# A change to a kernel

A Trainium2 kernel in raw Bass. Each change is traced through the code before it is run; then its result is given, and at the end why.

## The inputs

From the reference program:

~~~python
D_MODEL = 1024
BATCH = 1
SEQ = 1024
DEPTH = 1
DEC_BATCH = 1
DEC_SEQ = 512
PAST_LEN = 128
D_MIX = D_MODEL
HEAD_DIM = 64
CONV_W = 3 * D_MIX // 8
FOURIER_W = D_MIX // 4
SGU_W = D_MIX - CONV_W - FOURIER_W
CONV_HEADS = CONV_W // HEAD_DIM
FOURIER_GROUPS = FOURIER_W // HEAD_DIM
SGU_HEADS = SGU_W // HEAD_DIM
CONV_K = 3
CHUNK = 128
IN_W = 3 * CONV_W + FOURIER_W + 2 * SGU_W
SPLITS = (CONV_W, 2 * CONV_W, 3 * CONV_W, 3 * CONV_W + FOURIER_W, 3 * CONV_W + FOURIER_W + SGU_W)
N_EXPERTS = 16
CAPACITY_FACTOR = 2
D_EXPERT = D_MODEL
N_MOD = 6
EPS = 1e-6
kernel_name = 'hybrid_parallel_conv_fourier_sgu_ec_moe_encoder'
_drawn_inputs = setup_inputs
def setup_inputs(seed: int = 0) -> dict:
    key = jax.random.key(seed)
    ks = jax.random.split(key, 24)
    nrm = jax.random.normal
    f32 = jnp.float32
    return {
        'x_prompt': nrm(ks[0], (BATCH, SEQ, D_MODEL), f32),
        'x_sample': nrm(ks[1], (DEC_BATCH, DEC_SEQ, D_MODEL), f32),
        'c_prompt': nrm(ks[2], (BATCH, D_MODEL), f32),
        'c_sample': nrm(ks[3], (DEC_BATCH, D_MODEL), f32),
        'w_ada': nrm(ks[4], (DEPTH, D_MODEL, N_MOD * D_MODEL), f32) * (0.5 * D_MODEL ** -0.5),
        'b_ada': nrm(ks[5], (DEPTH, N_MOD * D_MODEL), f32) * 0.02,
        'g_mix': 1.0 + 0.02 * nrm(ks[6], (DEPTH, D_MODEL), f32),
        'w_in': nrm(ks[7], (DEPTH, D_MODEL, IN_W), f32) * D_MODEL ** -0.5,
        'conv_w': nrm(ks[8], (DEPTH, CONV_K, CONV_W), f32) * CONV_K ** -0.5,
        'g_sgu': 1.0 + 0.02 * nrm(ks[9], (DEPTH, SGU_W), f32),
        'w_spatial': nrm(ks[10], (DEPTH, SGU_HEADS, CHUNK, CHUNK), f32) * CHUNK ** -0.5,
        'b_spatial': 1.0 + 0.02 * nrm(ks[11], (DEPTH, SGU_HEADS, CHUNK), f32),
        'g_grp': 1.0 + 0.02 * nrm(ks[12], (DEPTH, D_MIX), f32),
        'w_out': nrm(ks[13], (DEPTH, D_MIX, D_MODEL), f32) * D_MIX ** -0.5,
        'g_ffn': 1.0 + 0.02 * nrm(ks[14], (DEPTH, D_MODEL), f32),
        'w_router': nrm(ks[15], (DEPTH, D_MODEL, N_EXPERTS), f32) * D_MODEL ** -0.5,
        'w_gate': nrm(ks[16], (DEPTH, N_EXPERTS, D_MODEL, D_EXPERT), f32) * D_MODEL ** -0.5,
        'w_up': nrm(ks[17], (DEPTH, N_EXPERTS, D_MODEL, D_EXPERT), f32) * D_MODEL ** -0.5,
        'w_down': nrm(ks[18], (DEPTH, N_EXPERTS, D_EXPERT, D_MODEL), f32) * D_EXPERT ** -0.5,
        'g_final': 1.0 + 0.02 * nrm(ks[19], (D_MODEL,), f32),
    }
def setup_inputs(seed=0):
    import zlib
    import numpy as np
    out = dict(_drawn_inputs(seed))
    spreads = {}
    factors = {'g_mix': 5.952,
     'g_sgu': 8.0,
     'b_spatial': 8.0,
     'g_grp': 8.0,
     'g_ffn': 8.0,
     'g_final': 2.829}
    for name, (base, spread) in spreads.items():
        noise = np.random.default_rng([zlib.crc32(name.encode()), seed]).standard_normal(out[name].shape)
        drawn = base * np.exp(spread * noise) if base else spread * noise
        out[name] = __import__('jax').numpy.asarray(drawn.astype(out[name].dtype))
    for name, factor in factors.items():
        out[name] = (out[name] * factor).astype(out[name].dtype)
    return out
~~~

## The kernel

This version passes the check below. Parts that the changes do not touch are left out, as marked.

~~~python
import numpy as np
import concourse.bass as bass
from concourse import mybir
P = 128
D = 1024
KB = D // P
W = (1024, 512)
BASE = (0, W[0])
TOK = sum(W)
NT = TOK // P
GT = 4
GW = GT * P
NG = tuple(w // GW for w in W)
TL = tuple(w // P for w in W)
T0 = (0, TL[0])
# ... lines 16 to 18 left out
COL = {"zb": 0, "zc": CONV_W, "za": 2 * CONV_W, "zf": 3 * CONV_W, "zu": 3 * CONV_W + FOUR_W,
       "zv": 3 * CONV_W + FOUR_W + SGU_W}
EPS = 1e-6
NE = 16
# ... lines 23 to 27 left out
RS, SR = 3, 4
# ... lines 29 to 35 left out
F32, F32R, U32 = mybir.dt.float32, mybir.dt.float32r, mybir.dt.uint32
ACT = mybir.ActivationFunctionType
# ... lines 38 to 54 stand in the diff
    out, blocks, ada = [], 0, 0
    for name in order:
        step = (name[:-1], int(name[-1]))
        out.append(step)
        if step[0] in COL:
            blocks += 1
# ... lines 61 to 65 left out
def weight_stream():
    out = []
    for s in range(2):
        for kind, i in z_steps(s):
            if kind == "ada":
                out.append(("ada", i))
            elif kind in COL:
                out.append(("wi", s, kind, i))
# ... lines 74 to 81 stand in the diff
def bank_events():
    events = []
# ... lines 84 to 87 left out
    def job(*key):
        opened(*key)
        filled(*key)
# ... lines 91 to 94 left out
        for half in range(2):
# ... lines 96 to 102 left out
    for kind, i in FIRST:
# ... lines 104 to 106 left out
    for kind, i in FIRST:
# ... lines 108 to 111 left out
    for kind, i in FIRST:
        filled(kind, 0, i, 0)
    x_blocks(0, 1, 6, 8)
    for kind, i in FIRST:
        filled(kind, 0, i, 1)
    for s in range(2):
        for n, (kind, i) in enumerate(z_steps(s)):
# ... lines 119 to 141 left out
            for what, t in ROUTER.get(n, ()) if s else ():
# ... lines 143 to 146 left out
                if what == "logits":
                    job("lg", 0, t)
            if s and n == AFF_STEP:
                for g in range(NG[0]):
                    job("aff", 0, g)
        for name in ("even", "odd"):
            for fb in range(2):
# ... lines 154 to 160 stand in the diff
            if t >= 3:
                job("lt", s, t - 3)
            if s and t == IDX_TILE:
                job("idx", 0)
            for k in NORMS:
                for h in range(2):
# ... lines 167 to 172 stand in the diff
                job("lg", s, t - 2)
        if s == 0:
# ... lines 175 to 191 left out
def drainer_of(key):
# ... lines 193 to 195 left out
    if name == "ssq":
        return "dve_sums"
    if name in ("hT", "h2T"):
        return "act" if key[3] % 2 == 0 else "dve"
    if name == "ab":
# ... lines 201 to 207 stand in the diff
    home, before, user, now_open, left = {}, {}, {}, set(), {b: -1 for b in range(8)}
    last_ada = max(n for n, (what, key) in enumerate(events) if key in ADA_HALF)
    for n, (what, key) in enumerate(events):
# ... lines 211 to 238 left out
def encoder_kernel(nc, a, y_p, y_s):
    K = 1024
# ... lines 241 to 243 left out
    def pair(name, offsets, shape, dt=F32):
        return [at(f"{name}{s}", offsets[s] * K, shape(W[s]), dt) for s in range(2)]
# ... lines 246 to 253 left out
    wo = at("wo", 96 * K, [KB, 2, D], F32R)
    xg = pair("xg", (128, 0), lambda w: [w // GW, GT, D])
# ... lines 256 to 264 stand in the diff
    ada_w = at("ada_w", 0, [2, 2, GT, D])
    v = pair("v", (156, 162), lambda w: [w // P, SGU_W])
    AB = pair("AB", (168, 168), lambda w: [w // (2 * P), 2, 2, 2, P])
    SQ = [pair(f"SQ{k}_", o, lambda w: [w]) for k, o in enumerate(((164, 166), (176, 172), (156, 162)))]
    sqt = [pair(f"sqt{k}_", o, lambda w: [w]) for k, o in enumerate(((160, 164), (180, 174), (160, 164)))]
# ... lines 270 to 273 left out
    shf_b = at("shf_b", 168 * K, [D])
    gsf_b = at("gsf_b", 172 * K, [D])
# ... lines 276 to 278 left out
    x2 = at("x2", 72 * K, [2, D])
    h2 = at("h2", 80 * K, [GT, D])
# ... lines 281 to 307 left out
    def small(name, shape, dt=F32):
        t = at(name, top[0], shape, dt)
        n = 4
        for x in shape:
            n *= x
        top[0] += (n + 31) // 32 * 32
        return t
# ... lines 315 to 320 stand in the diff
    gsm = small("gsm", [2, 2, 2, 2])
    ssx = small("ssx", [NT])
    rsx = small("rsx", [NT])
    ssv = small("ssv", [NT])
    rsy = small("rsy", [NT, 3])
    ss2 = small("ss2", [NT])
    rs2 = small("rs2", [NT])
# ... lines 328 to 335 left out
    rowg = small("rowg", [2, NE], U32)
    halfrow = small("halfrow", [1])
# ... lines 338 to 340 left out
    icur = small("icur", [2], U32)
# ... lines 342 to 351 left out
    def sems(*names):
        return [sem(n) for n in names]
# ... lines 354 to 357 left out
    home, before = bank_plan(events)
# ... lines 359 to 367 left out
    def wait_filled(eng, *key):
        eng.wait_ge(bank_filled, index[key] + 1)
    def wait_drained(eng, *key):
        eng.wait_ge(drained[drainer[key]], nth[key])
    def bank(*key):
        return ps[:, home[key], :]
# ... lines 374 to 409 left out
    rows_in, small_in, wsp_in, bsp_in = sems("rows_in", "small_in", "wsp_in", "bsp_in")
    brow_in, brow_zero = sems("brow_in", "brow_zero")
    ada_in = [sem(f"ada_in{i}") for i in range(2 * KB)]
    x_in = [sem(f"x_in{i}") for i in range(3)]
    gtm_in, ffn_in, gtf_in = sems("gtm_in", "ffn_in", "gtf_in")
# ... lines 415 to 418 left out
    gfin_in, fin_in, fin_out = sem("gfin_in"), [sem(f"fin_in{i}") for i in range(NT)], sem("fin_out")
    xe_in, scattered = sems("xe_in", "scattered")
    sp_tick, pool_tick = sems("sp_tick", "pool_tick")
    dve_step, act_step = sems("dve_step", "act_step")
# ... lines 423 to 432 stand in the diff
    t_filled, t_hi, t_lo = sems("t_filled", "t_hi", "t_lo")
# ... lines 434 to 440 stand in the diff
    x_of = (a["x_prompt"][0], a["x_sample"][0])
    seq_of = [0] * TL[0] + [1] * TL[1]
    def x_rows(tt):
        s = seq_of[tt]
        return x_of[s][P * (tt - T0[s]):P * (tt - T0[s] + 1), :]
# ... lines 446 to 461 left out
    with nc.Block() as block:
        @block.sync
        def _(sp):
# ... lines 465 to 470 left out
            def load_stream(n):
# ... lines 472 to 489 left out
                elif c[0] == "wi":
                    col = COL[c[2]] + P * c[3]
# ... lines 492 to 520 left out
            for s in range(2):
# ... lines 522 to 530 left out
                wait_filled(sp, "ssq", s, 1)
                sp.dma_start(gsf_b[:, :], mod_d[s:s + 1, 4 * D:5 * D].to_broadcast([P, D])).then_inc(ffn_in, 16)
# ... lines 533 to 542 left out
                for t in range(TL[s]):
                    tt = T0[s] + t
                    if s == 0 and t == GT:
# ... lines 546 to 552 stand in the diff
                    sp.dma_start(acc_d[P * tt:P * (tt + 1), :], x2[:, tt % 2, :]).then_inc(x2_out[tt % 2], 16)
                    sp.dma_start(h2_d[P * tt:P * (tt + 1), :], h2[:, tt % GT, :]).then_inc(h2_out[tt % GT], 16)
# ... lines 555 to 577 left out
            for tt in range(NT):
                sp.wait_ge(fin_ready, tt + 1)
                sp.dma_start(out_rows(tt), fin[tt][:, :]).then_inc(fin_out, 16)
            sp.wait_ge(fin_out, 16 * NT)
            sp.wait_ge(rows_out, 32)
# ... lines 583 to 588 stand in the diff
            pool.wait_ge(brow_zero, 2)
            for s in range(2):
# ... lines 591 to 606 left out
            def gather(e, copies):
                pool.tensor_copy(icur[:, :], rowg[:, :, bass.ds(e, 1)].rearrange("p a b -> p (a b)")
                                 ).then_inc(idx_cur, 1)
                pool.wait_ge(idx_cur, copies)
                pool.sem_inc(pool_tick, 1)
                pool.indirect_dma_start(xe[:, 0, :], None, h2_d, bass.IndirectOffsetOnAxis(ap=icur[:, 0:1], axis=0)
                                        ).then_inc(xe_in, 16)
                pool.indirect_dma_start(xe[:, 1, 0:D // 2], None, h2_half,
                                        bass.IndirectOffsetOnAxis(ap=icur[:, 1:2], axis=0)).then_inc(xe_in, 16)
            def scatter(e, copies):
                pool.tensor_copy(iscat[:, :], rowid[:, :, bass.ds(e, 1)].rearrange("p a b -> p (a b)")
                                 ).then_inc(idx_cur, 1)
                pool.wait_ge(idx_cur, copies)
                pool.wait_ge(ye_ready, e * 3 + 3)
                pool.sem_inc(pool_tick, 1)
                pool.indirect_dma_start(acc_d, bass.IndirectOffsetOnAxis(ap=iscat[:, 0:1], axis=0), ye[:, 0, :],
                                        None, compute_op=ALU.add).then_inc(scattered, 16)
                pool.indirect_dma_start(acc_d, bass.IndirectOffsetOnAxis(ap=iscat[0:CAP_S, 1:2], axis=0),
                                        ye[0:CAP_S, 1, :], None, compute_op=ALU.add).then_inc(scattered, 16)
                pool.wait_ge(scattered, e * 32 + 32)
                pool.nop().then_inc(ye_free, 1)
            pool.wait_ge(routed, 3)
            wait_filled(pool, "out", 1, TL[1] - 1, 1, 1)
            for i in range(GT):
                pool.wait_ge(h2_out[i], 16 * TL[0] // GT)
            pool.tensor_copy(icur[:, 0:1], rowg[:, 0, 0:1]).then_inc(idx_cur, 1)
# ... lines 633 to 655 stand in the diff
                                    bass.IndirectOffsetOnAxis(ap=iscat[0:CAP_S, 1:2], axis=0)).then_inc(accg_in, 16)
            pool.wait_ge(fin_out, 16 * NT)
# ... lines 658 to 664 left out
        def _(act):
            n_step, n_split = [0], [0]
            def step(ins):
                ins.then_inc(act_step, 1)
                n_step[0] += 1
            def after_step():
                act.wait_ge(act_step, n_step[0])
            def drain(ins, *key):
                assert drainer[key] == "act"
                ins.then_inc(drained["act"], 1)
            def split_hi(c):
                n = raw_n[c]
# ... lines 677 to 682 stand in the diff
                        wait_filled(act, "ssq", 0, 2)
                else:
# ... lines 685 to 687 left out
                act.activation(dst, wraw[:, n % RS, :], ACT.Copy).then_inc(ws_hi, 1)
# ... lines 689 to 715 left out
            def hT_drains(s, g, pairs):
                act.wait_ge(gsm_ready, 2 if pairs.stop <= 2 else 4)
                cols = slice(GW * g, GW * (g + 1))
                for i in pairs:
# ... lines 720 to 724 left out
                    step(act.activation(tmp, bank("hT", s, g, 2 * i), ACT.Identity, bias=shift_of(s, 2 * i),
                                        scale=scale_of(s, 2 * i)))
# ... lines 727 to 738 left out
            def squares(s, k, blocks):
                for b in blocks:
                    n = b - BLOCKS[k][0]
                    if n or k == 0:
                        act.wait_ge(sq_added, 5 * s + {(2, 1): 0, (2, 2): 1, (0, 0): 2, (0, 1): 2, (0, 2): 3, (1, 1): 4}[k, n])
                    act.activation((sqt if n else SQ)[k][s][:, :], Y[s][:, b, :], ACT.Square).then_inc(sq_done, 1)
# ... lines 745 to 748 left out
            def mixers(s):
# ... lines 750 to 753 left out
                for g in range(NG[s]):
                    cols = slice(GW * g, GW * (g + 1))
                    for kind, i in FIRST:
                        wait_filled(act, kind, s, i, g)
                        drain(act.activation(zfT[s][:, i, cols], bank(kind, s, i, g), ACT.Copy), kind, s, i, g)
                for n, (kind, i) in enumerate(z_steps(s)):
                    if kind in COL:
                        split_ahead(("wi", s, kind, i))
                    if (kind, i) == ("zc", 0):
                        act.wait_ge(var_v, s + 1)
                        r = ssv[:, T0[s]:T0[s] + TL[s]]
                        act.activation(r, r, ACT.Sqrt).then_inc(std_v, 1)
# ... lines 766 to 768 left out
                    for g in range(NG[s]):
                        cols = slice(GW * g, GW * (g + 1))
# ... lines 771 to 778 stand in the diff
                                act.wait_ge(x2_out[0], 16 * TL[0] // 2)
                                act.wait_ge(x2_out[1], 16 * TL[0] // 2)
                            drain(act.activation(Y[s][:, 5 + i, cols], bank("zu", s, i, g), ACT.Gelu_apprx_tanh),
                                  "zu", s, i, g)
                        if kind == "zv":
                            m = NG[s] * i + g
                            wait_filled(act, "zv", s, i, g)
                            if m >= 2:
# ... lines 787 to 792 stand in the diff
                        for c in range(TL[s] // 2):
                            wait_filled(act, "ab", s, c, 0)
                            drain(act.activation(AB[s][:, c, 1, :, :, :].rearrange("p a b c -> p (a b c)"),
                                                 bank("ab", s, c, 0), ACT.Copy), "ab", s, c, 0)
                    if (kind, i) == ("zb", 0):
                        wait_drained(act, "sv", s, 2, NG[s] - 1)
                        squares(s, 2, BLOCKS[2])
                    if (kind, i) == ("za", 1):
                        wait_drained(act, "zb", s, 0, NG[s] - 1)
# ... lines 802 to 804 left out
                    if (kind, i) == ("za", 2):
                        wait_drained(act, "zb", s, 1, NG[s] - 1)
# ... lines 807 to 809 left out
            def y_split_hi(s, blocks):
                for b in blocks:
                    act.activation(Yhl[s][:, :, b, 0, :], Y[s][:, b, :].rearrange("p (g n) -> p g n", n=GW), ACT.Copy,
                                   scale=VT[:, V_GGRP + b:V_GGRP + b + 1]).then_inc(y_hi, 1)
            def mixers_end(s):
                half = W[s] // 2
                def w_out_hi(n):
                    if s == 0:
                        split_next(n)
# ... lines 819 to 825 stand in the diff
                    for i in range(2):
                        act.wait_ge(mod_out[i], 32 * N_ADA // 2)
                for fb in range(2):
                    wait_filled(act, "even", s, fb)
                    drain(act.activation(Y[s][:, 3 + fb, half:2 * half].rearrange("p (k q) -> p q k", q=2),
                                         bank("even", s, fb)[:, 0:half].rearrange("p (q k) -> p q k", q=2), ACT.Copy),
                          "even", s, fb)
                w_out_hi(3)
                for fb in range(2):
# ... lines 835 to 842 stand in the diff
                wait_h2t_free(act, s, t)
                drain(act.activation(h2T[:, 0:GT, :].rearrange("p b n -> p (b n)"), bank("h2T", s, t, 0), ACT.Copy),
                      "h2T", s, t, 0)
            def lg_drain(s, t):
                wait_filled(act, "lg", s, t)
# ... lines 848 to 853 stand in the diff
                        h2T_drain(s, t - 2)
                    for h in range(2):
                        wait_filled(act, "out", s, t, NORMS[0], h)
# ... lines 857 to 861 left out
                        drain(act.activation(x2[:, tt % 2, GW * h:GW * (h + 1)], bank("out", s, t, NORMS[0], h), ACT.Copy,
                                             scale=rsy[:, tt, NORMS[0]:NORMS[0] + 1]), "out", s, t, NORMS[0], h)
# ... lines 864 to 872 left out
                    act.wait_ge(x2_ready, tt + 1)
                    if t >= GT:
# ... lines 875 to 882 stand in the diff
                        split_next(2)
                if s:
# ... lines 885 to 977 left out
        def _(pe):
# ... lines 979 to 1047 left out
            def w_in_block(s, kind, i):
# ... lines 1049 to 1051 left out
                for k in range(KB):
                    cols = slice(P * k, P * (k + 1))
# ... lines 1054 to 1103 left out
            def square_sums(s, k):
                pe.wait_ge(sq_added, 5 * s + {2: 2, 0: 4, 1: 5}[k])
                pe.wait_ge(ones_set, 1)
                out = open_bank("ssq", s, k)
                for t in range(TL[s]):
                    ins = pe.matmul(out[:, t:t + 1], SQ[k][s][:, P * t:P * (t + 1)], ones[:, :], start=True, stop=True)
                fill(ins, "ssq", s, k)
# ... lines 1111 to 1142 left out
            def w_out_tile(s, t):
                tile = slice(P * (t % GT), P * (t % GT + 1))
                for k in NORMS:
                    blocks = BLOCKS[k]
                    out = [open_bank("out", s, t, k, h) for h in range(2)]
                    if t == 0:
                        pe.wait_ge(y_lo, KB * s + (6, 8, 3)[k])
                        if s == 0:
                            pe.wait_ge(ws_lo, max(split_n["wo", b] for b in blocks) + 1)
                    for b in blocks:
                        for y, w in ((0, 0), (0, 1), (1, 0)):
                            for h in range(2):
                                last = b == blocks[-1] and y == 1
                                ins = mm(out[h], Yhl[s][:, t // GT, b, y, tile], wo[:, b, w, GW * h:GW * (h + 1)],
# ... lines 1157 to 1165 stand in the diff
                        tr = pe.transpose(out[:, P * b:P * (b + 1)], h2[:, t % GT, col:col + P], ident[:, :])
                    fill(tr, "h2T", s, t, half)
            def router_logits(s, t):
                out = open_bank("lg", s, t)
# ... lines 1170 to 1176 left out
            def router_tokens(s, t):
                out = open_bank("lt", s, t)
                wait_drained(pe, "lg", s, t)
# ... lines 1180 to 1222 left out
            z_first(0, 1, 2)
            z_first(0, 1, 3)
# ... lines 1225 to 1231 stand in the diff
                    if t >= 3:
                        router_tokens(s, t - 3)
                    if s and t == IDX_TILE:
# ... lines 1235 to 1255 left out
            def tokens(e):
                pe.wait_ge(xe_in, e * 32 + 32)
                for k in range(4):
                    for i in range(2):
                        cols = slice(P * (k + 4 * i), P * (k + 4 * i + 1))
# ... lines 1261 to 1320 left out
        def _(dve):
            n_step, n_split = [0], [0]
            def step(ins):
                ins.then_inc(dve_step, 1)
                n_step[0] += 1
            def after_step():
                dve.wait_ge(dve_step, n_step[0])
            def drain(ins, *key):
                ins.then_inc(drained[drainer[key]], 1)
# ... lines 1330 to 1344 left out
            for j in (2, 3):
                after_step()
                ins = dve.tensor_tensor(sel[:, :], sel[:, :], ident[:, 32 * j:32 * j + NE], ALU.add)
# ... lines 1348 to 1350 left out
            def ada_drain(n):
                cols = stage_r[:, n % 2, :]
# ... lines 1353 to 1356 left out
            def x_norm(s, g):
# ... lines 1358 to 1364 left out
                for t in range(GT):
                    x = xg[s][:, g, t, :]
                    dve.tensor_scalar(x, x, rsx[:, tt + t:tt + t + 1], None, ALU.mult).then_inc(xn_ready, 1)
            def hT_drains(s, g, pairs):
                cols = slice(GW * g, GW * (g + 1))
                for i in pairs:
# ... lines 1371 to 1373 left out
                    dve.tensor_scalar(tmp, bank("hT", s, g, b), scale_of(s, b), shift_of(s, b),
                                      ALU.mult, ALU.add).then_inc(ht_mod, 1)
                    wait_drained(dve, "hT", s, g, b - 1)
                    dve.tensor_tensor(hT[s][:, 1, b - 1, cols], ht_a[s][n % 2][:, :],
                                      hT[s][:, 0, b - 1, cols].bitcast(F32), ALU.subtract).then_inc(hT_lo, 1)
                    dve.wait_ge(hT_hi, n + 1)
                    drain(dve.tensor_tensor(hT[s][:, 1, b, cols], tmp, hT[s][:, 0, b, cols].bitcast(F32),
# ... lines 1381 to 1392 stand in the diff
                for t in range(TL[s]):
                    if t:
                        after_step()
                    step(dve.tensor_tensor_reduce(vjunk[s][:, :], v[s][:, t, :], v[s][:, t, :], 1.0, 0.0, ALU.mult,
                                                  ALU.add, r[:, t:t + 1]))
                after_step()
# ... lines 1399 to 1407 stand in the diff
                for t in range(TL[s]):
                    dve.tensor_scalar(v[s][:, t, :], v[s][:, t, :], r[:, t:t + 1], None, ALU.mult).then_inc(v_ready, 1)
            def ab_drains(s):
                for c in range(TL[s] // 2):
                    both = [AB[s][:, c, q, :, :, :].rearrange("p a b c -> p (a b c)") for q in range(2)]
                    wait_filled(dve, "ab", s, c, 1)
                    wait_drained(dve, "ab", s, c, 0)
                    step(dve.tensor_tensor(both[0], both[1], bank("ab", s, c, 1), ALU.add))
                    after_step()
                    drain(dve.tensor_tensor(both[1], both[1], bank("ab", s, c, 1), ALU.subtract), "ab", s, c, 1)
            def add_square(s, n):
                k, need = ((2, 2), (2, 3), (0, 5), (0, 6), (1, 8))[n]
                dve.wait_ge(sq_done, KB * s + need)
                if n:
                    dve.wait_ge(sq_added, 5 * s + n)
                dve.tensor_tensor(SQ[k][s][:, :], SQ[k][s][:, :], sqt[k][s][:, :], ALU.add).then_inc(sq_added, 1)
# ... lines 1424 to 1426 left out
                drain(dve.tensor_scalar(rsy[:, tiles, k], bank("ssq", s, k)[:, 0:TL[s]],
                                        1.0 / (CONV_W, FOUR_W, SGU_W)[k], EPS, ALU.mult, ALU.add), "ssq", s, k)
# ... lines 1429 to 1434 left out
            def mixers(s, between):
# ... lines 1436 to 1439 left out
                for n, (kind, i) in enumerate(z_steps(s)):
# ... lines 1441 to 1448 left out
                    if (kind, i) == ("zc", 2):
                        rs_inverse(s, 2)
                    for g in range(NG[s]):
                        cols = slice(GW * g, GW * (g + 1))
# ... lines 1453 to 1469 stand in the diff
                                dve.wait_ge(h2_out[j], 16 * TL[0] // GT)
                        v_sums(s)
                    if kind == "za":
                        wait_drained(dve, "za", s, i, NG[s] - 1)
# ... lines 1474 to 1484 left out
            def gating(s):
                dve.wait_ge(bsp_in, 16 * N_SGU)
                for i in range(3):
                    for g in range(NG[s]):
                        cols = slice(GW * g, GW * (g + 1))
# ... lines 1490 to 1498 left out
                        wait_drained(dve, "zu", s, i, g)
                        drain(dve.tensor_tensor(Y[s][:, 5 + i, cols], Y[s][:, 5 + i, cols], svt[:, :], ALU.mult),
                              "sv", s, i, g)
            n_y = [0]
            def y_split_lo(s, blocks):
                for b in blocks:
                    n_y[0] += 1
                    dve.wait_ge(y_hi, n_y[0])
                    dve.scalar_tensor_tensor(out=Yhl[s][:, :, b, 1, :],
                                             in0=Y[s][:, b, :].rearrange("p (g n) -> p g n", n=GW),
                                             scalar=VT[:, V_GGRP + b:V_GGRP + b + 1],
                                             in1=Yhl[s][:, :, b, 0, :].bitcast(F32), op0=ALU.mult, op1=ALU.subtract
                                             ).then_inc(y_lo, 1)
            def mixers_end(s):
                half = W[s] // 2
                def w_out_lo(n):
# ... lines 1515 to 1526 stand in the diff
                    o = bank("odd", s, fb)[:, 0:half].rearrange("p (q k) -> p q k", q=2)
                    e = Y[s][:, 3 + fb, half:2 * half].rearrange("p (k q) -> p q k", q=2)
# ... lines 1529 to 1538 stand in the diff
                wait_h2t_free(dve, s, t)
                drain(dve.tensor_copy(h2T[:, GT:KB, :].rearrange("p b n -> p (b n)"), bank("h2T", s, t, 1)),
                      "h2T", s, t, 1)
            def lt_drain(s, t):
                wait_filled(dve, "lt", s, t)
                drain(dve.tensor_copy(L[s][:, t, :], bank("lt", s, t)[:, 0:NE]), "lt", s, t)
            def residual(s):
                dve.wait_ge(gtm_in, 16 * (s + 1))
                for t in range(TL[s]):
# ... lines 1548 to 1554 left out
                    for k, before in zip(NORMS[1:], NORMS):
# ... lines 1556 to 1558 left out
                        for h in range(2):
# ... lines 1560 to 1562 left out
                            drain(dve.scalar_tensor_tensor(out=o, in0=bank("out", s, t, k, h),
# ... lines 1564 to 1568 left out
                    wait_drained(dve, "out", s, t, NORMS[2], 1)
# ... lines 1570 to 1572 left out
                    after_step()
                    dve.tensor_tensor(o, o, xr[:, tt % 2, :], ALU.add).then_inc(x2_ready, 1)
                    if t == 0:
                        dve.wait_ge(ffn_in, 48 * (s + 1))
# ... lines 1577 to 1596 stand in the diff
                        split_next(2)
                if s:
# ... lines 1599 to 1638 left out
            def topk_end(s):
                cap = CAPS[s]
                first, second = slice(0, NE), slice(HALF_AT, HALF_AT + NE)
                v0, i0, other, where = vals[first, 0:cap], idxf[first, 0:cap], merge_v[first, 0:cap], merge_i[first, 0:cap]
                after_step()
                step(dve.tensor_copy(other, vals[second, 0:cap][:, ::-1]))
                step(dve.tensor_scalar(where, idxu[second, 0:cap][:, ::-1], float(W[s] // 2), None, ALU.add))
                step(dve.tensor_copy(i0, idxu[first, 0:cap]))
                after_step()
                step(dve.tensor_tensor(merge_m[first, 0:cap], v0, other, ALU.is_ge))
                step(dve.tensor_tensor(i0, i0, where, ALU.subtract))
                after_step()
                step(dve.tensor_tensor(v0, v0, other, ALU.max))
                step(dve.tensor_tensor(i0, i0, merge_m[first, 0:cap], ALU.mult))
                after_step()
                ins = dve.tensor_tensor(i0, i0, where, ALU.add)
                if s:
                    step(ins)
                    after_step()
                    ins = dve.tensor_copy(idxf[0:NE, CAP_S:2 * CAP_S], idxf[0:NE, 0:CAP_S])
# ... lines 1659 to 1671 stand in the diff
                if s:
                    dve.tensor_scalar(rowg[:, 1, :], bank("idx", 1)[:, NE:2 * NE], 2.0, halfrow[:, 0:1], ALU.mult, ALU.add
                                      ).then_inc(routed, 1)
                else:
                    dve.tensor_copy(rowg[:, 0, :], bank("idx", 0)[:, NE:2 * NE]).then_inc(routed, 1)
                if s:
                    dve.tensor_copy(rowy[0:cap, :], bank("idx", 1)[0:cap, 2 * NE - 1:2 * NE]).then_inc(routed, 1)
                dve.wait_ge(routed, 7 if s else 3)
                drain(dve.memset(tick[:, 0:1], 0.0), "idx", s)
                wait_drained(dve, "idx", s)
            def mod_drain(half):
                dve.wait_ge(brow_in, 16 * 6)
                wait_filled(dve, "adam", half)
                drain(dve.tensor_tensor(stage_m[:, half, :], ada_bank("adam", half), brow_m[:, half, :], ALU.add),
# ... lines 1686 to 1753 left out
            def outputs(e):
# ... lines 1755 to 1759 left out
                for n in range(2):
                    cols = slice(GW * n, GW * (n + 1))
# ... lines 1762 to 1809 left out
            def last_outputs():
# ... lines 1811 to 1820 left out
                for n in range(2):
                    cols = slice(GW * n, GW * (n + 1))
# ... lines 1823 to 1863 left out
~~~

## The check

Each version is built for the chip and then run in the instruction-level simulator with its race detector on. The run must end, and the outputs must be finite and agree with the reference within bounds. A version can fail by a data race, a semaphore race, a deadlock, NaN or inf, wrong values, a read of memory that it has not written, or a refusal by the build. The simulator fills memory that was never written with NaN and refuses most reads of bytes that still belong to an earlier tile. The race detector takes semaphore waits and drains, with what follows from them, as order. Queue order serves between TensorE's matmuls and transposes, except in the row-tile case below; on another engine it does not order a compute instruction's write after an earlier compute instruction's read, whatever the distance. It also counts as data races, when nothing orders them, two engines on one PSUM bank and 32-partition quadrant, reads included; two matmuls from different row tiles of one tiling mode into one bank and quadrant; and two Pool instructions in which different Q7 cores both read or both write the same 16 partitions, the cores being counted from each operand's start partition. A wait on an engine's compute instruction covers its earlier compute instructions. Most reads of SBUF or PSUM bytes last written under another tensor's name are refused, padding included.

## Change 1, to the kernel above

~~~diff
--- before.py
+++ after.py
@@ -38,17 +38,17 @@
 ALU = mybir.AluOpType
 AX = mybir.AxisListType
 V_C, V_GMIX, V_GGRP, V_CONV, V_GSGU, V_N = 0, 16, 24, 32, 41, 44
-IDX_TILE = 1
+IDX_TILE = 2
 HALF_AT = 32
 NORMS = (2, 0, 1)
 BLOCKS = (range(0, 3), range(3, 5), range(5, 8))
 SPLIT_ORDER = [b for k in NORMS for b in BLOCKS[k]]
-ROUTER = {2: (("tokens", 5), ("blocks", 6)), 3: (("logits", 6),), 4: (("tokens", 6), ("blocks", 7)), 6: (("logits", 7),),
-          8: (("tokens", 7),)}
-SOFTMAX_STEP, AFF_STEP = 8, 10
-ROUNDS = {11: 2, 12: 2, 14: 1, 15: 2, 16: 2, 17: 1, 19: 2, 20: 2, 21: 1, 22: 1}
+ROUTER = {2: (("tokens", 5), ("blocks", 6)), 3: (("logits", 6),), 4: (("tokens", 6), ("blocks", 7)), 5: (("logits", 7),),
+          6: (("tokens", 7),)}
+SOFTMAX_STEP, AFF_STEP = 6, 8
+ROUNDS = {9: 1, 10: 2, 11: 2, 12: 2, 14: 2, 15: 2, 16: 2, 17: 1, 19: 1, 20: 1}
 FIRST = (("zf", 0), ("zf", 1))
-WO_AHEAD = {("zb", 1): 6, ("zc", 2): 7}
+WO_AHEAD = {("zb", 0): 5, ("zb", 1): 6, ("zc", 2): 7}
 def z_steps(s):
     order = ["zf0", "zf1", "zv0", "ab0", "zv1", "vt0", "zv2", "vt1", "zu0", "vt2", "zu1", "zu2", "zc0", "sv0", "za0", "zb0",
              "zc1", "za1", "ssq2", "zb1", "zc2", "za2", "zb2"]
@@ -74,8 +74,8 @@
                 if s == 0 and (kind, i) in WO_AHEAD:
                     out.append(("wo", WO_AHEAD[kind, i]))
         if s == 0:
-            out += [("dft", 0, 0), ("dft", 0, 1), ("wo", 5), ("dft", 0, 2), ("dft", 0, 3)]
-            out += [("wo", b) for b in (0, 1, 2, 3, 4)]
+            out += [("dft", 0, 0), ("dft", 0, 1), ("dft", 0, 2), ("wo", 0), ("dft", 0, 3)]
+            out += [("wo", b) for b in (1, 2, 3, 4)]
         else:
             out += [("dft", 1, m) for m in range(TL[1] // 2)]
     return out
@@ -154,7 +154,6 @@
                 opened(name, s, fb)
             for fb in range(2):
                 filled(name, s, fb)
-        job("ssq", s, 0)
         for t in range(TL[s]):
             if t >= 2:
                 router_blocks(s, t - 2)
@@ -167,6 +166,8 @@
                     opened("out", s, t, k, h)
                 for h in range(2):
                     filled("out", s, t, k, h)
+                if t == 0 and k == NORMS[0]:
+                    job("ssq", s, 0)
             if t == 0:
                 job("ssq", s, 1)
             if t >= 2:
@@ -201,7 +202,7 @@
         return "dve" if key[3] else "act"
     if name == "out":
         return "act" if key[3] == NORMS[0] else "dve"
-    return "act" if name in ("zc", "zf", "zu", "zv", "lg", "even") else "dve"
+    return "act" if name in ("zc", "zf", "zu", "zv", "vt", "lg", "even") else "dve"
 ADA_HALF = {("adam", 0): 0, ("mod", 0): 1, ("adam", 1): 0, ("mod", 1): 1, ("ada", 0): 0, ("ada", 1): 1, ("ada", 2): 0,
             ("ada", 3): 1}
 def bank_plan(events):
@@ -256,9 +257,8 @@
     ht_a = [[at(f"ht_a{s}{n}", o * K, [GW]) for n, o in enumerate(offs)] for s, offs in enumerate(((160, 162), (176, 178)))]
     ht_d = [[at(f"ht_d{s}{n}", o * K, [GW]) for n, o in enumerate(offs)] for s, offs in enumerate(((164, 166), (196, 162)))]
     xjunk = pair("xjunk", (168, 16), lambda w: [D])
-    zc_sb = pair("zc_sb", (128, 88), lambda w: [w])
-    a_pad = pair("a_pad", (132, 90), lambda w: [w + 2])
-    cv = pair("cv", (137, 93), lambda w: [w])
+    zca = pair("zca", (128, 88), lambda w: [w])
+    cv = pair("cv", (132, 90), lambda w: [w])
     zfT = pair("zfT", (142, 80), lambda w: [2, w])
     vF = pair("vF", (150, 84), lambda w: [2, GW])
     vjunk = pair("vjunk", (132, 90), lambda w: [SGU_W])
@@ -315,6 +315,7 @@
     silw = small("silw", [KB, 32])
     ident = small("ident_sb", [P])
     ones = small("ones", [1])
+    eps = small("eps", [1])
     VT = small("VT", [V_N])
     silc = small("silc", [16])
     modT = small("modT", [2, 2, 4, 2])
@@ -423,10 +424,10 @@
     ones_set, silw_zero, silc_ready, silw_ready = sems("ones_set", "silw_zero", "silc_ready", "silw_ready")
     ssx_ready, var_x, std_x, xn_ready = sems("ssx_ready", "var_x", "std_x", "xn_ready")
     gsm_ready, ht_mod, hT_hi, hT_lo = sems("gsm_ready", "ht_mod", "hT_hi", "hT_lo")
-    var_v, std_v, v_ready, pads_set = sems("var_v", "std_v", "v_ready", "pads_set")
+    var_v, std_v, v_ready, conv_done = sems("var_v", "std_v", "v_ready", "conv_done")
     y_hi, y_lo, sq_done, sq_added, std_y, rsy_ready = sems("y_hi", "y_lo", "sq_done", "sq_added", "std_y", "rsy_ready")
-    gsf_ready, x2_ready, ss2_ready, var_2, std_2, h2_ready = sems(
-        "gsf_ready", "x2_ready", "ss2_ready", "var_2", "std_2", "h2_ready")
+    gsf_ready, x2_ready, ss2_ready, std_2, h2_ready, h2_first = sems(
+        "gsf_ready", "x2_ready", "ss2_ready", "std_2", "h2_ready", "h2_first")
     sel_ready, wrt_in, exp_in, exp_out, aff_ready, topk_ready, routed = sems(
         "sel_ready", "wrt_in", "exp_in", "exp_out", "aff_ready", "topk_ready", "routed")
     w_hi, w_split = sems("w_hi", "w_split")
@@ -434,7 +435,7 @@
     gu_filled, lo_copied, gu_summed = sems("gu_filled", "lo_copied", "gu_summed")
     silu_done, hid_done, hid_hi, hid_lo = sems("silu_done", "hid_done", "hid_hi", "hid_lo")
     d_used, ysl_copied, ye_sum, ye_ready, ye_free = sems("d_used", "ysl_copied", "ye_sum", "ye_ready", "ye_free")
-    gate_cur, idx_cur = sems("gate_cur", "idx_cur")
+    gate_cur, idx_cur, first_rows = sems("gate_cur", "idx_cur", "first_rows")
     ssf_ready, var_f, std_f, rsf_ready, fin_ready = sems("ssf_ready", "var_f", "std_f", "rsf_ready", "fin_ready")
     accg_in, rows_sum, ssr_ready, var_r, std_r, rows_ready, rows_out, root_set = sems(
         "accg_in", "rows_sum", "ssr_ready", "var_r", "std_r", "rows_ready", "rows_out", "root_set")
@@ -546,7 +547,7 @@
                         wait_filled(sp, "out", 0, GT - 1, 1, 1)
                         load_x(1, 0)
                     if s == 0 and t == TL[0] - 1:
-                        for n in range(2):
+                        for n in range(RS):
                             load_stream(n_next[0])
                             n_next[0] += 1
                     sp.wait_ge(h2_ready, tt + 1)
@@ -583,6 +584,7 @@
         @block.gpsimd
         def _(pool):
             pool.memset(ones[:, :], 1.0).then_inc(ones_set, 1)
+            pool.memset(eps[:, :], EPS).then_inc(ones_set, 1)
             pool.memset(silw[:, :, :], 0.0).then_inc(silw_zero, 1)
             pool.memset(brow_m[:, :, :], 0.0).then_inc(brow_zero, 1)
             pool.memset(brow_r[:, :, :], 0.0).then_inc(brow_zero, 1)
@@ -633,23 +635,22 @@
             pool.wait_ge(idx_cur, 1)
             pool.indirect_dma_start(xe[:, 0, :], None, h2_d[0:W[0], :],
                                     bass.IndirectOffsetOnAxis(ap=icur[:, 0:1], axis=0)).then_inc(xe_in, 16)
-            pool.wait_ge(routed, 7)
-            pool.tensor_copy(icur[:, 1:2], rowg[:, 1, 0:1]).then_inc(idx_cur, 1)
             for i in range(2):
                 pool.wait_ge(x2_out[i], 16 * NT // 2)
             for i in range(GT):
                 pool.wait_ge(h2_out[i], 16 * NT // GT)
             pool.nop().then_inc(ye_free, 1)
-            pool.wait_ge(idx_cur, 2)
+            pool.wait_ge(first_rows, 1)
             pool.indirect_dma_start(xe[:, 1, 0:D // 2], None, h2_half,
                                     bass.IndirectOffsetOnAxis(ap=icur[:, 1:2], axis=0)).then_inc(xe_in, 16)
+            pool.wait_ge(routed, 7)
             with pool.Fori(0, NE - 1) as e:
                 pool.wait_ge(t_filled, e * 4 + 4)
-                gather(e + 1, e * 2 + 3)
-                scatter(e, e * 2 + 4)
+                gather(e + 1, e * 2 + 2)
+                scatter(e, e * 2 + 3)
             pool.tensor_copy(iscat[:, :], rowid[:, :, NE - 1:NE].rearrange("p a b -> p (a b)")).then_inc(idx_cur, 1)
             pool.wait_ge(gu_filled, NE * FB)
-            pool.wait_ge(idx_cur, NE * 2 + 1)
+            pool.wait_ge(idx_cur, NE * 2)
             pool.indirect_dma_start(accg[:, 0, :], None, acc_d, bass.IndirectOffsetOnAxis(ap=iscat[:, 0:1], axis=0)
                                     ).then_inc(accg_in, 16)
             pool.indirect_dma_start(accg[0:CAP_S, 1, :], None, acc_d,
@@ -677,6 +678,8 @@
                 act.wait_ge(ws_in[n % RS], 16 * (n // RS + 1))
                 if c[0] == "wo":
                     dst = wo[:, c[1], 0, :]
+                    if c[1] == 5:
+                        wait_filled(act, "ab", 0, TL[0] // 2 - 1, 1)
                     if c[1] == 6:
                         wait_filled(act, "vt", 0, 2, NG[0] - 1)
                     if c[1] == 7:
@@ -771,8 +774,8 @@
                         if kind == "zc":
                             wait_filled(act, "zc", s, i, g)
                             if i:
-                                wait_drained(act, "za", s, i - 1, g)
-                            drain(act.activation(zc_sb[s][:, cols], bank("zc", s, i, g), ACT.Copy), "zc", s, i, g)
+                                act.wait_ge(conv_done, 3 * s + i)
+                            drain(act.activation(zca[s][:, cols], bank("zc", s, i, g), ACT.Copy), "zc", s, i, g)
                         if kind == "zu":
                             wait_filled(act, "zu", s, i, g)
                             if s and not i and not g:
@@ -787,6 +790,13 @@
                                 wait_filled(act, "vt", s, (m - 2) // NG[s], (m - 2) % NG[s])
                             drain(act.activation(vF[s][:, m % 2, :], bank("zv", s, i, g), ACT.Gelu_apprx_tanh),
                                   "zv", s, i, g)
+                        if kind == "vt":
+                            wait_filled(act, "vt", s, i, g)
+                            if s and not i:
+                                act.wait_ge(h2_ready, T0[1])
+                            drain(act.activation(v[s][:, GT * g:GT * (g + 1), P * i:P * (i + 1)],
+                                                 bank("vt", s, i, g).rearrange("p (a n) -> p a n", a=GT), ACT.Copy),
+                                  "vt", s, i, g)
                     if kind == "ab":
                         if s:
                             act.wait_ge(h2_ready, T0[1])
@@ -819,7 +829,6 @@
                 wait_filled(act, "zb", s, 2, NG[s] - 1)
                 y_split_hi(s, range(5, KB))
                 wait_drained(act, "zb", s, 2, NG[s] - 1)
-                w_out_hi(1)
                 y_split_hi(s, range(3))
                 squares(s, 0, (2,))
                 if s == 0:
@@ -835,8 +844,8 @@
                     wait_drained(act, "odd", s, fb)
                     y_split_hi(s, [3 + fb])
                 w_out_hi(2)
+                squares(s, 1, BLOCKS[1])
                 rs_root(s, 0)
-                squares(s, 1, BLOCKS[1])
                 act.wait_ge(rsy_ready, 3 * s + 1)
             def h2T_drain(s, t):
                 wait_filled(act, "h2T", s, t, 0)
@@ -848,6 +857,7 @@
                 wait_lgt_free(act, s, t)
                 drain(act.activation(lgT[:, :], bank("lg", s, t)[:, 0:P], ACT.Copy), "lg", s, t)
             def residual(s):
+                act.wait_ge(ones_set, 2)
                 for t in range(TL[s]):
                     tt = T0[s] + t
                     if t >= 2:
@@ -875,8 +885,9 @@
                         act.wait_ge(h2_out[tt % GT], 16 * (tt // GT))
                     act.activation(h2[:, tt % GT, :], x2[:, tt % 2, :], ACT.Square, accum_out=ss2[:, tt:tt + 1]
                                    ).then_inc(ss2_ready, 1)
-                    act.wait_ge(var_2, tt + 1)
-                    act.activation(rs2[:, tt:tt + 1], rs2[:, tt:tt + 1], ACT.Sqrt).then_inc(std_2, 1)
+                    act.wait_ge(ss2_ready, tt + 1)
+                    act.activation(rs2[:, tt:tt + 1], ss2[:, tt:tt + 1], ACT.Sqrt, bias=eps[:, :], scale=1.0 / D
+                                   ).then_inc(std_2, 1)
                     if s == 0 and t == GT + 1:
                         x_stats(1, 0)
                     if s == 0 and t == GT + 2:
@@ -1157,9 +1168,14 @@
                                          b == blocks[0] and y == w == 0, last)
                                 if last:
                                     fill(ins, "out", s, t, k, h)
+                    if t == 0 and k == NORMS[0]:
+                        square_sums(s, 0)
             def router_blocks(s, t):
-                pe.wait_ge(h2_ready, T0[s] + t + 1)
                 for half in range(2):
+                    if T0[s] + t == NT - 1 and half == 0:
+                        pe.wait_ge(h2_first, 1)
+                    else:
+                        pe.wait_ge(h2_ready, T0[s] + t + 1)
                     out = open_bank("h2T", s, t, half)
                     for b in range(GT):
                         col = P * (GT * half + b)
@@ -1225,7 +1241,6 @@
             for s in range(2):
                 mixers(s)
                 sequence_dft(s)
-                square_sums(s, 0)
                 for t in range(TL[s]):
                     if t >= 2:
                         router_blocks(s, t - 2)
@@ -1381,12 +1396,15 @@
                                             ALU.subtract), "hT", s, g, b)
             def convolution(s, i):
                 w = [VT[:, V_CONV + 3 * k + i:V_CONV + 3 * k + i + 1] for k in range(3)]
-                step(dve.tensor_scalar(cv[s][:, :], a_pad[s][:, 1:1 + W[s]], w[1], None, ALU.mult))
-                for k in (0, 2):
-                    after_step()
-                    step(dve.scalar_tensor_tensor(out=cv[s][:, :], in0=a_pad[s][:, k:k + W[s]], scalar=w[k],
-                                                  in1=cv[s][:, :], op0=ALU.mult, op1=ALU.add))
+                w_, a_, out = W[s], zca[s], cv[s]
+                step(dve.tensor_scalar(out[:, :], a_[:, :], w[1], None, ALU.mult))
                 after_step()
+                step(dve.scalar_tensor_tensor(out=out[:, 1:w_], in0=a_[:, 0:w_ - 1], scalar=w[0], in1=out[:, 1:w_],
+                                              op0=ALU.mult, op1=ALU.add))
+                after_step()
+                dve.scalar_tensor_tensor(out=out[:, 0:w_ - 1], in0=a_[:, 1:w_], scalar=w[2], in1=out[:, 0:w_ - 1],
+                                         op0=ALU.mult, op1=ALU.add).then_inc(conv_done, 1)
+                dve.wait_ge(conv_done, 3 * s + i + 1)
             def v_sums(s):
                 r = ssv[:, T0[s]:T0[s] + TL[s]]
                 wait_drained(dve, "vt", s, 2, NG[s] - 1)
@@ -1399,9 +1417,6 @@
                 dve.tensor_scalar(r, r, 1.0 / SGU_W, EPS, ALU.mult, ALU.add).then_inc(var_v, 1)
             def v_norm(s):
                 r = ssv[:, T0[s]:T0[s] + TL[s]]
-                for n, col in enumerate((0, W[s] + 1)):
-                    dve.memset(a_pad[s][:, col:col + 1], 0.0).then_inc(pads_set, 1)
-                dve.wait_ge(pads_set, 2 * (s + 1))
                 dve.wait_ge(std_v, s + 1)
                 step(dve.reciprocal(r, r))
                 after_step()
@@ -1453,17 +1468,12 @@
                         if kind == "za":
                             wait_filled(dve, "za", s, i, g)
                             wait_drained(dve, "zc", s, i, g)
-                            drain(dve.tensor_tensor(a_pad[s][:, 1 + GW * g:1 + GW * (g + 1)], bank("za", s, i, g),
-                                                    zc_sb[s][:, cols], ALU.mult), "za", s, i, g)
+                            drain(dve.tensor_tensor(zca[s][:, cols], bank("za", s, i, g), zca[s][:, cols], ALU.mult),
+                                  "za", s, i, g)
                         if kind == "zb":
                             wait_filled(dve, "zb", s, i, g)
                             drain(dve.tensor_tensor(Y[s][:, i, cols], bank("zb", s, i, g), cv[s][:, cols], ALU.mult),
                                   "zb", s, i, g)
-                        if kind == "vt":
-                            wait_filled(dve, "vt", s, i, g)
-                            drain(dve.tensor_copy(v[s][:, GT * g:GT * (g + 1), P * i:P * (i + 1)],
-                                                  bank("vt", s, i, g).rearrange("p (a n) -> p a n", a=GT)),
-                                  "vt", s, i, g)
                     if (kind, i) == ("vt", 2):
                         if s:
                             for j in range(2, GT):
@@ -1515,12 +1525,9 @@
                     if s == 0:
                         split_next(n)
                 y_split_lo(s, range(5, KB))
-                w_out_lo(1)
                 y_split_lo(s, range(3))
                 add_square(s, 3)
-                if s:
-                    topk_end(0)
-                w_out_lo(3)
+                w_out_lo(2)
                 for fb in range(2):
                     wait_filled(dve, "odd", s, fb)
                     wait_drained(dve, "even", s, fb)
@@ -1529,10 +1536,11 @@
                     step(dve.tensor_tensor(Y[s][:, 3 + fb, 0:half].rearrange("p (k q) -> p q k", q=2), o, e, ALU.add))
                     after_step()
                     drain(dve.tensor_tensor(e, e, o, ALU.subtract), "odd", s, fb)
+                w_out_lo(1)
                 y_split_lo(s, (3, 4))
                 w_out_lo(2)
+                add_square(s, 4)
                 rs_var(s, 0)
-                add_square(s, 4)
                 rs_inverse(s, 0)
             def h2T_drain(s, t):
                 wait_filled(dve, "h2T", s, t, 1)
@@ -1577,20 +1585,23 @@
                         dve.scalar_tensor_tensor(out=gsf_b[:, :], in0=gsf_b[:, :], scalar=1.0, in1=gffn_b[:, :],
                                                  op0=ALU.add, op1=ALU.mult).then_inc(gsf_ready, 1)
                         dve.wait_ge(gsf_ready, s + 1)
+                    if s and t == 0:
+                        topk_end(0)
                     if s and t == TL[1] - 1:
                         h2T_drain(1, t - 1)
                         lt_drain(1, t - 2)
                     r = rs2[:, tt:tt + 1]
-                    dve.wait_ge(ss2_ready, tt + 1)
-                    dve.tensor_scalar(r, ss2[:, tt:tt + 1], 1.0 / D, EPS, ALU.mult, ALU.add).then_inc(var_2, 1)
                     dve.wait_ge(std_2, tt + 1)
                     step(dve.reciprocal(r, r))
                     after_step()
-                    hh = h2[:, tt % GT, :]
-                    step(dve.scalar_tensor_tensor(out=hh, in0=x2[:, tt % 2, :], scalar=r, in1=gsf_b[:, :],
-                                                  op0=ALU.mult, op1=ALU.mult))
-                    after_step()
-                    dve.tensor_tensor(hh, hh, shf_b[:, :], ALU.add).then_inc(h2_ready, 1)
+                    parts = 2 if tt == NT - 1 else 1
+                    for n in range(parts):
+                        cols = slice(D // parts * n, D // parts * (n + 1))
+                        hh = h2[:, tt % GT, cols]
+                        step(dve.scalar_tensor_tensor(out=hh, in0=x2[:, tt % 2, cols], scalar=r, in1=gsf_b[:, cols],
+                                                      op0=ALU.mult, op1=ALU.mult))
+                        after_step()
+                        dve.tensor_tensor(hh, hh, shf_b[:, cols], ALU.add).then_inc(h2_first if n + 1 < parts else h2_ready, 1)
                     if s == 0 and t == GT + 1:
                         x_norm(1, 0)
                     if s == 0 and t == GT + 2:
@@ -1659,13 +1670,16 @@
                 ins.then_inc(topk_ready, 1)
             def chosen(s):
                 cap = CAPS[s]
-                wait_filled(dve, "idx", s)
                 if s:
                     step(dve.memset(halfrow[0:CAP_S, :], float(2 * BASE[s])))
                     step(dve.memset(halfrow[CAP_S:P, :], float(2 * BASE[s] + 1)))
                     step(dve.memset(gates[cap:P, s, :], 0.0))
                     step(dve.memset(rowid[cap:P, s, :], 0))
                     after_step()
+                wait_filled(dve, "idx", s)
+                if s:
+                    dve.tensor_scalar(icur[:, 1:2], bank("idx", 1)[:, NE:NE + 1], 2.0, halfrow[:, 0:1], ALU.mult, ALU.add
+                                      ).then_inc(first_rows, 1)
                 dve.tensor_copy(gates[0:cap, s, :], bank("idx", s)[0:cap, 0:NE]).then_inc(routed, 1)
                 dve.tensor_scalar(rowid[0:cap, s, :], bank("idx", s)[0:cap, NE:2 * NE], float(BASE[s]), None, ALU.add
                                   ).then_inc(routed, 1)
~~~

### Trace

1. The hunks in order.
- Constants: `IDX_TILE` 2, earlier `ROUTER`/softmax/`AFF` steps, new `ROUNDS`, wo 5 at zb0.
- Stream tail: wo 0 sits between dft 2 and dft 3, then wo 1..4.
- `ssq s,0` moves after the first `out` pair in the events and on PE.
- `vt` is drained by ACT.
- `zca` merges `zc_sb` and `a_pad`; `cv` moves to 132/90.
- New `eps`, `conv_done`, `h2_first`, `first_rows`; `var_2` and `pads_set` go.
- SP loads `RS` chunks at s=0, t=7.
- Pool takes the first `icur` column from DVE; idx_cur counts drop by one.
- wo 5 gets its own wait; the `w_out_hi`/`w_out_lo` calls are regrouped; `squares(s, 1)` precedes `rs_root(s, 0)`.
- ACT computes the Sqrt from ss2 with bias eps.
- The convolution works unpadded. `topk_end(0)` moves to residual t=0. The last h2 tile is done in halves. `chosen` is reordered.

2. Constants. Old ROUNDS total 2+2+1+2+2+1+2+2+1+1 = 16; new 1+2+2+2+2+2+2+1+1+1 = 16. Softmax stays on the step of tokens 7, aff two steps later, rounds one after that. Logits 7 at step 5 follow blocks 7 at step 4, as logits 6 follow blocks 6. The addresses of the affinity buffers are left out.

3. wo splits. Does the count match? Old tail: six blocks, 1+3+2. New tail: five blocks, ACT 3+2 and DVE 2+1+2 = 5. DVE takes its first two after ACT's first two; ACT's three wait for `even` and loads, and the third's load waits for DVE's first. DVE then drains `odd`, for which ACT waits later. Raw slots: wo 2 needs the lo of wo 0 and wo 4 that of wo 1, both issued by DVE before or without needing them. No cycle shows.

4. Where does wo 5 land? wo starts at 96K with 8K a block, so block 5 is 136K to 144K. The old cv0 (137 to 141) was there; the new one ends at 136. zfT0 starts at 142, and its PE reads end with `ab 0, 3, 1`, for which ACT waits. xg0 was consumed before that. Block 4 (128 to 136) covers zca0 and cv0; ACT has waited for zb 2 drained before any tail split. Closed.

5. s=1 overlays. h2 is 80K to 96K; slot 2 is 88 to 92. zca1 is 88 to 90 and cv1 90 to 92. DVE waits on h2_out[2] and [3] before v_sums, and ACT writes zca1 only after `act.wait_ge(var_v, s + 1)`. vjunk1 shares 90 with cv1, both written by DVE, with `after_step()` at the end of the sums. PE's blocks 6 precede the vt 2 fill that DVE waits behind.

6. Convolution. ACT writes zca for block i after `conv_done` reaches 3s+i, which convolution i-1 raised; DVE multiplies in place after zc is drained. Taps: w[0] times a[t-1] into out[1:w], w[2] times a[t+1] into out[0:w-1]; the missing edge terms are the old zero pads. Each overlapping write to cv has a wait in front, and the last op is awaited at 3s+i+1. Correct values.

7. vt on ACT. Can ACT lock? For s=0 ACT at zv1 waits for vt(0,0), then vt(0,1), filled by PE after both zv1 fills. ACT drains vt 0 next, then zv2 waits for vt 1. PE needs banks for zv2 and vt 1 only, and the older zv1 and vt 0 drains are already issued. The event order zv1, vt 0, zv2 equals ACT's drain order, so `nth` agrees. v0 (156 to 168) held xg0 and the ht buffers; PE's fills come after all hT parts were ready. v1 (162 to 168) has the h2_ready 8 wait, and ht_d1 at 162 is closed by the same hT dependence. ACT may read PSUM and write SBUF in fp32.

8. ssq s,0. PE fills out k=2 h=0, h=1, then ssq 0, the event order. It waits for sq_added 5s+4, which DVE reaches through add_square 3. Out k=2 needs y_lo 8s+3 and wo 5..7, all issued earlier by ACT and DVE. rs_var 0 on DVE and rs_root 0 on ACT come after everything PE needs there. Even when a bank is reused in a ring of six, ssq 0 would follow `even 0`. SQ0 is read later than before; the load waits at the start of the residual are left out.

9. `squares(s, 1)` earlier: SQ1_0 at 176 and sqt1_0 at 180 lie over AB0 (168 to 184). ACT has waited for both `odd` drains, which follow PE's last AB reads, and these also order the Y blocks 3 and 4. add_square 4 needs sq_done 8, now issued before rs_root. No circular wait.

10. Norm of x2. ACT writes ss2, waits for `ss2_ready` tt+1, then writes rs2; bias `eps` is [P,1], awaited with ones_set 2. PE's wait for 1 is met by Pool's first memset, the same engine issuing both. DVE waits for std_2, which also covers ACT's Square output in h2.

11. Last tile, tt=11: columns 0:512 raise h2_first, 512:1024 raise h2_ready to 12. PE half 0 reads columns 0..511 behind h2_first, half 1 waits for 12. SP still waits for h2_ready 12 before storing.

12. Pool. DVE writes `icur[:, 1:2]` from bank column NE, the old `rowg[:, 1, 0:1]` formula, with halfrow set and awaited. The flying gather reads column 0 only, other bytes. idx_cur: 1 after the first copy; e=0 gives 2 and 3; e=14 gives 30 and 31; the tail gives 32 = NE*2. Gather e+1 rewrites icur only after t_filled, behind PE's wait for xe_in, so the old index read is finished. `routed` 7 precedes the loop's rowg and rowid reads. DVE's later routed increments cover the first_rows read before the idx bank is released.

13. topk_end(0) at t=0 needs only DVE results; PE opens idx 0 at t=2, and DVE reaches it at t=0 without PE's tile 1 output. The site of `chosen(0)` is left out, but a later IDX_TILE only relaxes it. The third SP load needs the slot of `zv` 0 of s=1, split in `residual(0)` at t=7.

14. Forecast. No fault follows from the printed lines. The riskiest new access is ACT's write of zca over DVE's convolution reads, closed by `act.wait_ge(conv_done, 3 * s + i)`. Remaining doubt sits in unprinted placements, chiefly for the later ssq read and the earlier router steps. The version is expected to pass.

Verdict before the run: it passes the check (chance of passing: 77 in 100).

### Result

The version passed the check. It also gave the right result on a Trainium2 chip.

## Why change 1 passed

A near version failed with a semaphore race:

~~~text
SemaphoreRace: DVE (I-6658) increments semaphore 227:idx_cur from 1 to 2 and is not ordered after Pool (I-649)'s wait for it >= 1, which can be met by Pool (I-646) (incremented it to 1) and also by this update: on hardware the wait may pass after either.
~~~

From that version to this one:

~~~diff
--- before.py
+++ after.py
@@ -436,5 +436,5 @@
     silu_done, hid_done, hid_hi, hid_lo = sems("silu_done", "hid_done", "hid_hi", "hid_lo")
     d_used, ysl_copied, ye_sum, ye_ready, ye_free = sems("d_used", "ysl_copied", "ye_sum", "ye_ready", "ye_free")
-    gate_cur, idx_cur = sems("gate_cur", "idx_cur")
+    gate_cur, idx_cur, first_rows = sems("gate_cur", "idx_cur", "first_rows")
     ssf_ready, var_f, std_f, rsf_ready, fin_ready = sems("ssf_ready", "var_f", "std_f", "rsf_ready", "fin_ready")
     accg_in, rows_sum, ssr_ready, var_r, std_r, rows_ready, rows_out, root_set = sems(
@@ -641,5 +641,5 @@
                 pool.wait_ge(h2_out[i], 16 * NT // GT)
             pool.nop().then_inc(ye_free, 1)
-            pool.wait_ge(idx_cur, 2)
+            pool.wait_ge(first_rows, 1)
             pool.indirect_dma_start(xe[:, 1, 0:D // 2], None, h2_half,
                                     bass.IndirectOffsetOnAxis(ap=icur[:, 1:2], axis=0)).then_inc(xe_in, 16)
@@ -647,9 +647,9 @@
             with pool.Fori(0, NE - 1) as e:
                 pool.wait_ge(t_filled, e * 4 + 4)
-                gather(e + 1, e * 2 + 3)
-                scatter(e, e * 2 + 4)
+                gather(e + 1, e * 2 + 2)
+                scatter(e, e * 2 + 3)
             pool.tensor_copy(iscat[:, :], rowid[:, :, NE - 1:NE].rearrange("p a b -> p (a b)")).then_inc(idx_cur, 1)
             pool.wait_ge(gu_filled, NE * FB)
-            pool.wait_ge(idx_cur, NE * 2 + 1)
+            pool.wait_ge(idx_cur, NE * 2)
             pool.indirect_dma_start(accg[:, 0, :], None, acc_d, bass.IndirectOffsetOnAxis(ap=iscat[:, 0:1], axis=0)
                                     ).then_inc(accg_in, 16)
@@ -1680,5 +1680,5 @@
                 if s:
                     dve.tensor_scalar(icur[:, 1:2], bank("idx", 1)[:, NE:NE + 1], 2.0, halfrow[:, 0:1], ALU.mult, ALU.add
-                                      ).then_inc(idx_cur, 1)
+                                      ).then_inc(first_rows, 1)
                 dve.tensor_copy(gates[0:cap, s, :], bank("idx", s)[0:cap, 0:NE]).then_inc(routed, 1)
                 dve.tensor_scalar(rowid[0:cap, s, :], bank("idx", s)[0:cap, NE:2 * NE], float(BASE[s]), None, ALU.add
~~~

The easiest break is the handoff of the first gather indices. Pool copies `icur[:, 0:1]`, increments `idx_cur` and waits for it to reach 1. DVE now writes `icur[:, 1:2]` itself, after `wait_filled(dve, "idx", s)`, and nothing orders that write after Pool's wait.

In the near version that write also incremented `idx_cur`. Its message names DVE's I-6658 taking it from 1 to 2, unordered after Pool's I-649 wait for 1, which Pool's I-646 could also meet. Had DVE incremented first, the wait could pass before Pool's own copy was complete. The rule behind the message: a wait must not be open to a second increment that is ordered neither after the wait nor after the increments that the wait counts.

Here DVE increments `first_rows`, the only increment printed for it, and Pool's `pool.wait_ge(first_rows, 1)` stands before the second gather. Every printed `idx_cur` increment is Pool's. The counts follow: 1 after the first copy, 2 and 3 in loop trip 0, 30 and 31 in trip 14, and 32 at the tail, equal to `NE * 2`. The two first writes touch different columns. Pool rewrites both columns only in `gather`, after it has waited for `first_rows` and `t_filled`.

The trace in hindsight. The forecast was right. Step 12 decided it: its counts 1, 2, 3, 30, 31 and 32 recount correctly, and it separates the two columns. It never asked whether increments from two engines could meet one wait, so the separate semaphore went unexamined. Step 1 is false in "Pool takes the first `icur` column from DVE": DVE writes `icur[:, 1:2]`, the second column, and Pool copies column 0 itself. Step 8's "ring of six" is a guess. Step 8 on the later ssq read, step 2 on the router addresses and step 13 on the site of `chosen(0)` rested on left-out lines. The simulator pass settles those doubts for the checker; the separate chip run gave the right result.

To carry over. When a write moves to another engine, check whether its increment can meet an earlier wait on the same semaphore while it is ordered neither after that wait nor after the increments that the wait counts, and then recount every later wait value.
